# A change to a kernel

A Trainium2 kernel in Tile. Each change is traced through the code before it is run; then its result is given, and at the end why.

## The inputs

From the reference program:

~~~python
D_MODEL = 2048
BATCH = 1
SEQ = 256
DEPTH = 1
CONV_CH = D_MODEL // 2
CONV_K = 31
HEAD_DIM = 128
HEADS_PER_GROUP = 4
DILATED_GROUPS = ((128, 1), (512, 4), (2048, 16))
N_GROUPS = len(DILATED_GROUPS)
N_ATTN_HEADS = HEADS_PER_GROUP * N_GROUPS
ATTN_WIDTH = N_ATTN_HEADS * HEAD_DIM
ATTN_OUT_WIDTH = HEADS_PER_GROUP * HEAD_DIM
BAND_BLOCK = 128
OFF_Q = 2 * CONV_CH
OFF_K = OFF_Q + ATTN_WIDTH
OFF_V = OFF_K + ATTN_WIDTH
OFF_G = OFF_V + ATTN_WIDTH
IN_COLS = OFF_G + 2 * D_MODEL
PEER_HEADS = 8
PEER_NKEYS = 128
PEER_EXPERTS = PEER_NKEYS * PEER_NKEYS
PEER_TOPK = 16
PEER_QDIM = 256
PEER_HALF = PEER_QDIM // 2
PEER_CHUNK = 128
EPS = 1e-6
kernel_name = "hybrid_conv_dilatedattn_peer_adaln"
_drawn_inputs = setup_inputs
def setup_inputs(seed: int = 0) -> dict:
    key = jax.random.key(seed)
    ks = jax.random.split(key, 24)
    D, L = D_MODEL, DEPTH
    nrm = lambda k, shape, s: jax.random.normal(k, shape, jnp.float32) * s
    return {
        "x": nrm(ks[0], (BATCH, SEQ, D), 1.0),
        "c": nrm(ks[1], (BATCH, D), 1.0),
        "norm1_g": 1.0 + nrm(ks[2], (L, D), 0.02),
        "norm2_g": 1.0 + nrm(ks[3], (L, D), 0.02),
        "w_ada": nrm(ks[4], (L, D, 6 * D), 0.5 * D ** -0.5),
        "b_ada": nrm(ks[5], (L, 6 * D), 0.01),
        "w_in": nrm(ks[6], (L, D, IN_COLS), D ** -0.5),
        "conv_dw": nrm(ks[7], (L, CONV_K, CONV_CH), CONV_K ** -0.5),
        "conv_db": nrm(ks[8], (L, CONV_CH), 0.01),
        "conv_ln_g": 1.0 + nrm(ks[9], (L, CONV_CH), 0.02),
        "conv_ln_b": nrm(ks[10], (L, CONV_CH), 0.01),
        "w_conv_out": nrm(ks[11], (L, CONV_CH, D), CONV_CH ** -0.5),
        "b_conv_out": nrm(ks[12], (L, D), 0.01),
        "q_norm_g": 1.0 + nrm(ks[13], (L, N_ATTN_HEADS, HEAD_DIM), 0.02),
        "k_norm_g": 1.0 + nrm(ks[14], (L, N_ATTN_HEADS, HEAD_DIM), 0.02),
        "w_attn_o": nrm(ks[15], (L, ATTN_OUT_WIDTH, D), ATTN_OUT_WIDTH ** -0.5),
        "w_out": nrm(ks[16], (L, D, D), D ** -0.5),
        "peer_w_q": nrm(ks[17], (L, D, PEER_HEADS * PEER_QDIM), D ** -0.5),
        "peer_sub_keys": nrm(ks[18], (L, PEER_HEADS, 2, PEER_NKEYS, PEER_HALF), PEER_HALF ** -0.5),
        "peer_w_up": nrm(ks[19], (L, PEER_EXPERTS, D), D ** -0.5),
        "peer_w_down": nrm(ks[20], (L, PEER_EXPERTS, D), PEER_HEADS ** -0.5),
    }
def setup_inputs(seed=0):
    import zlib
    import numpy as np
    out = dict(_drawn_inputs(seed))
    spreads = {}
    factors = {'norm1_g': 8.0,
     'norm2_g': 22.509,
     'b_ada': 6.273,
     'conv_db': 35.296,
     'conv_ln_g': 25.219,
     'conv_ln_b': 52.955,
     'b_conv_out': 37.258,
     'q_norm_g': 8.0,
     'k_norm_g': 8.0}
    for name, (base, spread) in spreads.items():
        noise = np.random.default_rng([zlib.crc32(name.encode()), seed]).standard_normal(out[name].shape)
        drawn = base * np.exp(spread * noise) if base else spread * noise
        out[name] = __import__('jax').numpy.asarray(drawn.astype(out[name].dtype))
    for name, factor in factors.items():
        out[name] = (out[name] * factor).astype(out[name].dtype)
    return out
~~~

## The kernel

This version passes the check below. Parts that the changes do not touch are left out, as marked.

~~~python
from collections import deque
from contextlib import ExitStack
import concourse.bass as bass
import concourse.tile as tile
from concourse import mybir
from concourse._compat import with_exitstack
F32 = mybir.dt.float32
F32R = mybir.dt.float32r
BF = mybir.dt.bfloat16
I32 = mybir.dt.int32
U32 = mybir.dt.uint32
AF = mybir.ActivationFunctionType
OP = mybir.AluOpType
AX = mybir.AxisListType.X
PSUM = bass.MemoryType.PSUM
P = 128
T = 256
D = 2048
NK = D // P
ADA = 6 * D
CH = 1024
TAPS = 31
INC = 10752
OFF_Q, OFF_K, OFF_V, OFF_G = 2048, 3584, 5120, 6656
NH = 12
H8 = 8
TOPK = 16
EPS = 1e-6
NEG = -1e30
RATE = 0.75
EQ = 32
LA, LB = 3, 2
RAW_BUFS, HI_BUFS, LO_BUFS = (4, 3), 4, 3
class Unit:
    def __init__(self, load, halves):
        self.load = load
        self.halves = halves
        self.raw = None
        self.left = 0
        self.ring = 0
class Half:
    def __init__(self, mm, a=None, b=None, uses_raw_in="b", after=()):
        self.mm = mm
        self.a = a
        self.b = b
        self.rel = uses_raw_in
        self.after = list(after)
        self.pe = True
        self.hi = None
        self.lo = None
        self.unit = None
@with_exitstack
def layer_kernel(ctx, tc, x, c, norm1_g, norm2_g, w_ada, b_ada, w_in, conv_dw, conv_db, conv_ln_g,
# ... lines 54 to 57 left out
    def dap(t, off, ap):
        return bass.AP(tensor=t.tensor, offset=t.offset + off, ap=ap)
    consts = ctx.enter_context(tc.tile_pool(name="consts", bufs=1))
    main = ctx.enter_context(tc.tile_pool(name="main", bufs=1))
    dram = ctx.enter_context(tc.tile_pool(name="dram", bufs=1, space=bass.MemoryType.DRAM))
    x1_dram = dram.tile([P, 2, D], F32, name="x1_dram")
    def split_a(h, src):
        h.hi = main.tile([P, 1024], F32R, name="hi", tag="hi", bufs=HI_BUFS)
        nc.scalar.copy(h.hi, src)
    def split_b(h, src, eng):
        h.lo = main.tile([P, 1024], F32R, name="lo", tag="lo", bufs=LO_BUFS)
        eng.tensor_tensor(h.lo, src, h.hi.bitcast(F32), op=OP.subtract)
    turn = [0]
    def load_raw(ring=0):
        if ring == 0:
            return main.tile([P, 2048], F32, name="raw", tag="raw", bufs=RAW_BUFS[0])
        turn[0] += 1
        return wk.tile([P, 2048], F32, name="raw1", tag="c8" + "abc"[turn[0] % 3])
    def weight_unit(w_ap, mm, after=((), ()), pool_lo=(False, False)):
        u = Unit(None, [])
        def load():
            raw = load_raw()
            view = raw.rearrange("p (a b) -> p a b", a=4)
            if isinstance(w_ap, list):
                for i, ap in enumerate(w_ap):
                    part = view[32 * i:32 * (i + 1)] if ap.ap[0][1] == 32 else view[:, :, P * i:P * (i + 1)]
                    nc.sync.dma_start(part, ap)
            else:
                nc.sync.dma_start(view, w_ap)
            u.raw = raw
# ... lines 88 to 98 left out
    class Stream:
        def __init__(self):
            self.units = []
            self.halves = []
            self.loaded = 0
            self.na = self.nb = self.nm = 0
            self.tick = 0
            self.bg = [[], []]
            self.due = {}
            self.budget = 0.0
            self.rate = 1.2
            self.live = [0, 0]
        def add(self, u, load_before=0):
            self.units.insert(len(self.units) - load_before, u)
            u.left = len(u.halves)
            for h in u.halves:
                h.unit = u
                self.halves.append(h)
        def pump_loads(self):
            while self.loaded < len(self.units):
                u = self.units[self.loaded]
                if self.live[u.ring] == RAW_BUFS[u.ring]:
                    break
                self.live[u.ring] += 1
                u.load()
                self.loaded += 1
        def release(self, h):
            h.unit.left -= 1
            if h.unit.left == 0:
                self.live[h.unit.ring] -= 1
            self.pump_loads()
        def at(self, delay, fn):
            self.due.setdefault(self.tick + delay, []).append(fn)
        def spread(self, gen, q=0):
            self.bg[q].append([self.tick, gen])
        def step(self, q):
            item = self.bg[q][0]
            try:
                cost, delay = next(item[1])
            except StopIteration:
                self.bg[q].pop(0)
                return 0.0
            item[0] = self.tick + delay
            return cost
        def pop_bg(self):
            self.budget = min(self.budget + self.rate, 2 * self.rate)
            for q in (1, 0):
                while self.bg[q] and self.budget > 0 and self.bg[q][0][0] <= self.tick:
                    self.budget -= self.step(q)
        def finish(self, gen=None):
            for q in (0, 1):
                while self.bg[q] and (gen is None or any(i[1] is gen for i in self.bg[q])):
                    self.step(q)
        def run(self, upto=None):
            n = len(self.halves)
            end = n if upto is None else upto
            self.pump_loads()
            while self.nm < end:
                s = self.nm
                while self.na < min(s + LA + 1, n):
                    h = self.halves[self.na]
                    self.na += 1
                    if h.a:
                        h.a(h)
                        if h.rel == "a":
                            self.release(h)
                    while self.nb < self.na - (LA - LB):
                        self.emit_b()
                while self.nb < min(s + LB + 1, n):
                    self.emit_b()
                h = self.halves[s]
                if h.pe:
                    for fn in self.due.pop(self.tick, ()):
                        fn()
                h.mm(h)
                if h.rel == "m":
                    self.release(h)
                self.nm += 1
                if h.pe:
                    self.tick += 1
                for fn in reversed(h.after):
                    self.due.setdefault(self.tick, []).insert(0, fn)
                if h.pe:
                    self.pop_bg()
        def emit_b(self):
            h = self.halves[self.nb]
            self.nb += 1
            if h.b:
                h.b(h)
                if h.rel == "b":
                    self.release(h)
        def flush(self):
            while self.due:
                for fn in self.due.pop(min(self.due)):
                    fn()
    st = Stream()
    T2 = {}
    p1 = ExitStack()
    pc1 = p1.enter_context(tc.tile_pool(name="pc1", bufs=1))
    wk = p1.enter_context(tc.tile_pool(name="wk", bufs=1))
    stage = pc1.tile([P, P], F32, name="stage")
    stage2 = pc1.tile([80, P], F32, name="stage2")
    dwrow = [wk.tile([P, 512], F32, name="dwrow", tag=tag) for tag in ("yc", "bc")]
    def rows(t, off, n):
        return dap(t, off, [[P, n], [1, P]])
    def rows_perm(t, off):
        return dap(t, off, [[32, 16], [512, 4], [1, 32]])
    stage0 = pc1.tile([16, P], F32, name="stage0")
    nc.scalar.dma_start(stage0, rows(c, 0, 16))
    ident = consts.tile([P, P], F32, name="ident")
    ij = pc1.tile([P, P], I32, name="ij")
    nc.gpsimd.iota(ij, pattern=[[1, P]], base=0, channel_multiplier=-1)
    nc.vector.tensor_scalar(ident, ij, 0.0, None, op0=OP.is_equal)
    ones = consts.tile([P, P], F32, name="ones")
    nc.vector.memset(ones, 1.0)
    eps_col = consts.tile([P, 1], F32, name="eps_col")
# ... lines 215 to 223 left out
    big16 = main.tile([P, 2, D], F32, name="xin", tag="big16")
    h1 = {}
    ps0 = ExitStack()
    psz = ps0.enter_context(tc.tile_pool(name="psz0", bufs=1, space=PSUM))
    def zt(shape, name):
        return psz.tile(shape, F32, name=name, tag="z", bufs=4)
    def tt_(shape, name):
        return psz.tile(shape, F32, name=name, tag="t", bufs=4)
    cols = consts.tile([P, 112], F32, name="cols")
    cols2 = consts.tile([P, 80], F32, name="cols2")
    sc = consts.tile([P, NK], F32, name="silu_c")
    b1 = pc1.tile([P, 16], F32, name="b1")
    A1 = pc1.tile([P, NK], F32, name="A1")
    B1 = pc1.tile([P, NK], F32, name="B1")
    A2 = consts.tile([P, NK], F32, name="A2")
    B2 = consts.tile([P, NK], F32, name="B2")
    def ada_ap(col, k0):
        return dap(w_ada, k0 * P * ADA + col, [[ADA, P], [P * ADA, 4], [1, 512]])
    def ada_unit(col, k0, state, done=None, fast=True, late=False):
        u = Unit(None, [])
        u.ring = int(fast)
        def load():
            u.raw = load_raw(u.ring)
            nc.sync.dma_start(u.raw.rearrange("p (a b) -> p a b", a=4), ada_ap(col, k0))
        def mm(h):
            if k0 == 0:
                state["acc"] = (T2["pool"] if late else wk).tile([P, 2 if fast else 1, 512], F32, name="acc", tag="acc", bufs=2)
            for kk in range(4):
                k = k0 + kk
                src = u.raw[:, kk * 512:(kk + 1) * 512]
                acc = state["acc"][:, k % 2 if fast else 0]
                if fast:
                    if k < 2:
                        nc.vector.tensor_scalar(acc, src, sc[:, k:k + 1], None, op0=OP.mult)
                    else:
                        nc.vector.scalar_tensor_tensor(acc, src, sc[:, k:k + 1], acc, op0=OP.mult, op1=OP.add)
                elif k < 1:
                    nc.scalar.activation(acc, src, AF.Copy, scale=sc[:, k:k + 1])
                else:
                    nc.scalar.activation(src, src, AF.Copy, scale=sc[:, k:k + 1])
                    nc.gpsimd.tensor_tensor(acc, acc, src, op=OP.add)
            if fast and k0 == NK - 4:
                both = state["acc"]
                nc.vector.tensor_tensor(both[:, 0], both[:, 0], both[:, 1], op=OP.add)
        u.load = load
        u.halves = [Half(mm=mm, uses_raw_in="m", after=[done] if done else ())]
        h = u.halves[0]
        h.pe = False
        if not fast:
            h.a, h.mm, h.rel = mm, lambda h: None, "a"
        return u
    def col_sums(ps, acc, at, perm_cols=False):
        for j in range(4):
            nc.tensor.matmul(ps[:, at + j:at + j + 1], lhsT=acc[:, 0, j * P:(j + 1) * P], rhs=ones[:, 0:1],
                             start=True, stop=True)
    ssq = pc1.tile([P, 2], F32, name="ssq")
    rstd = pc1.tile([P, 2], F32, name="rstd")
    def rms1():
        junk = main.tile([P, 2, D], F32, name="junk", tag="hT_hi")
        for t in range(2):
            nc.scalar.activation(junk[:, t], big16[:, t], AF.Square, accum_out=ssq[:, t:t + 1])
        h1["hi"] = main.tile([P, NK, T], F32R, name="h1hi", tag="hT_hi")
        h1["lo"] = main.tile([P, NK, T], F32R, name="h1lo", tag="hT_lo")
        nc.scalar.activation(rstd, ssq, AF.Sqrt, scale=1.0 / D, bias=eps_col)
        nc.vector.reciprocal(rstd, rstd)
        for t in range(2):
            nc.vector.tensor_scalar(big16[:, t], big16[:, t], rstd[:, t:t + 1], None, op0=OP.mult)
    def h_chunk(src, k0, n, A, B, hi, lo, col_of):
        for k in range(k0, k0 + n, 2):
            pt = tt_([P, 2, T], "pt")
            for kk in range(2):
                for t in range(2):
                    nc.tensor.transpose(pt[:, kk, t * P:(t + 1) * P], col_of(src, t, k + kk), ident)
            for kk in range(2):
                q = k + kk
                tmp = wk.tile([P, 512], F32, name="htmp", tag="t2k", bufs=4)
                nc.scalar.activation(hi[:, q, :], pt[:, kk, :], AF.Identity, scale=A[:, q:q + 1], bias=B[:, q:q + 1])
                nc.vector.tensor_scalar(tmp[:, :T], pt[:, kk, :], A[:, q:q + 1], B[:, q:q + 1], op0=OP.mult, op1=OP.add)
                nc.vector.tensor_tensor(lo[:, q, :], tmp[:, :T], hi[:, q, :].bitcast(F32), op=OP.subtract)
    accs = {}
    def start_chunk(ch):
        ps = tt_([P, 8], "adaps")
        col_sums(ps, accs["s", ch]["acc"], 0)
        col_sums(ps, accs["h", ch]["acc"], 4)
        sl = slice(4 * ch, 4 * ch + 4)
        nc.vector.tensor_tensor(A1[:, sl], ps[:, 0:4], b1[:, sl], op=OP.add)
        nc.vector.tensor_tensor(A1[:, sl], A1[:, sl], cols[:, 16 + 4 * ch:20 + 4 * ch], op=OP.mult)
        nc.vector.tensor_tensor(B1[:, sl], ps[:, 4:8], cols[:, 32 + 4 * ch:36 + 4 * ch], op=OP.add)
        h_chunk(big16, 4 * ch, 4, A1, B1, h1["hi"], h1["lo"], lambda s, t, k: s[:, t, k * P:(k + 1) * P])
    def w_ap(w, ncols, k0, col):
        return dap(w, k0 * P * ncols + col, [[ncols, P], [P * ncols, 4], [1, 512]])
    def block_units(w, ncols, nk, col, act_hi, act_lo, done, ap=None, pool_lo=(False, False)):
        cell = {}
        units = []
        for k0 in range(0, nk, 4):
            def mm(n, hi, lo, k0=k0):
                if "ps" not in cell:
                    cell["ps"] = [zt([P, 512], "z") for _ in range(2)]
                for kk in range(2):
                    k = k0 + 2 * n + kk
                    first, last = k == 0, k == nk - 1
                    for t in range(2):
                        z = cell["ps"][t]
                        ah, al = act_hi(k, t), act_lo(k, t)
                        nc.tensor.matmul(z, lhsT=ah, rhs=hi[:, kk], start=first, stop=False)
                        nc.tensor.matmul(z, lhsT=ah, rhs=lo[:, kk], start=False, stop=False)
                        nc.tensor.matmul(z, lhsT=al, rhs=hi[:, kk], start=False, stop=last)
            after = ((), [lambda: done(cell["ps"])] if (done and k0 + 4 == nk) else ())
            units.append(weight_unit(ap(k0, col) if ap else w_ap(w, ncols, k0, col), mm, after, pool_lo))
        return units
    h_hi = lambda k, t: h1["hi"][:, k, t * P:(t + 1) * P]
    h_lo = lambda k, t: h1["lo"][:, k, t * P:(t + 1) * P]
    def in_block(col, done, **kw):
        return block_units(w_in, INC, NK, col, h_hi, h_lo, done, **kw)
    uT = wk.tile([P, 8, 30 + T], F32, name="uT", tag="uT")
    nc.gpsimd.memset(uT[:, :, 0:30], 0.0)
    def t2k(name, bufs=4):
        return wk.tile([P, 512], F32, name=name, tag="t2k", bufs=bufs)
    sg = {}
    def glu_gate(j):
        def done(z):
            for t in range(2):
                sg[j, t] = t2k("sg")
                nc.scalar.activation(sg[j, t], z[t], AF.Sigmoid)
        return done
    def glu(j):
        def done(z):
            for t in range(2):
                u = sg[j, t]
                nc.vector.tensor_tensor(u, z[t], u, op=OP.mult)
            def tr():
                for t in range(2):
                    pt = tt_([P, 4, P], "pu")
                    for i in range(4):
                        nc.tensor.transpose(pt[:, i, :], sg[j, t][:, i * P:(i + 1) * P], ident)
                    nc.scalar.copy(uT[:, 4 * j:4 * j + 4, 30 + t * P:30 + (t + 1) * P], pt)
                st.at(1, lambda: st.spread(conv(j)))
            st.at(2, tr)
        return done
    pq = ExitStack()
    pqp = pq.enter_context(tc.tile_pool(name="pq", bufs=1))
    vv = pqp.tile([P, 2, NH * P], F32, name="vv")
    qk = {(w, b): pqp.tile([P, 2 * 512], F32, name=f"{w}{b}") for w in "qk" for b in range(3)}
    oT = {}
    def head_T(w, h):
        return qk[w, h // 4].rearrange("p (h t) -> p h t", h=4)[:, h % 4]
    def qk_done(w, b, gcol):
        z = qk[w, b].rearrange("p (t c) -> p t c", t=2)
        qn = []
        for t in range(2):
            sq = t2k("sq")
            ss = pc1.tile([P, 4], F32, name="ss", tag="ss", bufs=4)
# ... lines 376 to 383 left out
        def tr():
            for t in range(2):
                pt = tt_([P, 4, P], "pqk")
                for i in range(4):
                    nc.tensor.transpose(pt[:, i, :], qn[t][:, i * P:(i + 1) * P], ident)
                g = cols2[:, gcol + 4 * b:gcol + 4 * b + 4]
                nc.vector.tensor_tensor(qk[w, b].rearrange("p (h t) -> p h t", h=4)[:, :, t * P:(t + 1) * P], pt,
                                        g[:, :, None].to_broadcast([P, 4, P]), op=OP.mult)
        st.at(2, tr)
    def part_unit(dst, col, ch, done=None, pool_lo=(True, True)):
        cell = {}
        def mm(n, hi, lo):
            if n == 0:
                cell["ps"] = [tt_([P, 512], "zv") for _ in range(2)]
            for t in range(2):
                z = cell["ps"][t]
                for kk in range(2):
                    k = 4 * ch + 2 * n + kk
                    nc.tensor.matmul(z, lhsT=h_hi(k, t), rhs=hi[:, kk], start=n == 0 and kk == 0, stop=False)
                    nc.tensor.matmul(z, lhsT=h_hi(k, t), rhs=lo[:, kk], start=False, stop=False)
                    nc.tensor.matmul(z, lhsT=h_lo(k, t), rhs=hi[:, kk], start=False, stop=n == 1 and kk == 1)
        def part_done():
            for t in range(2):
                if ch == 0:
                    nc.scalar.copy(dst[t], cell["ps"][t])
                else:
                    nc.vector.tensor_tensor(dst[t], cell["ps"][t], dst[t], op=OP.add)
            if done and ch == 3:
                done()
        return weight_unit(w_ap(w_in, INC, 4 * ch, col), mm, ((), [part_done]), pool_lo)
    def qk_unit(w, b, ch):
        col = OFF_Q if w == "q" else OFF_K
        return part_unit([qk[w, b][:, t * 512:(t + 1) * 512] for t in range(2)], col + b * 512, ch,
                         lambda: qk_done(w, b, 0 if w == "q" else 12))
    def v_unit(b, ch):
        return part_unit([vv[:, t, b * 512:(b + 1) * 512] for t in range(2)], OFF_V + b * 512, ch)
    first = [(CH, glu_gate(0)), (0, glu(0))]
    blocks = {col: in_block(col, done, pool_lo=(True, True)) for col, done in first}
    def ada_start(ch):
        s_state, h_state = {}, {}
        accs["s", ch], accs["h", ch] = s_state, h_state
        us = [ada_unit(D + ch * 512, k0, s_state) for k0 in range(0, NK, 4)]
        us += [ada_unit(ch * 512, k0, h_state) for k0 in range(0, NK, 4)]
        last = us[-1].halves[0]
        last.mm = lambda h, old=last.mm: (old(h), start_chunk(ch))
        return us
# ... lines 430 to 434 left out
    for ch in range(4):
# ... lines 436 to 439 left out
        ws = [ks[0], vs[0], ks[1], vs[1], ks[2], vs[2], qs[0], gs[0], qs[1], gs[1], qs[2]]
        for n, w in enumerate(ws):
            st.add(w, 3 if n == 0 else 0)
            m = len(ws) - 1
# ... lines 444 to 461 left out
    def small_1():
        pst = tt_([P, 112], "pst")
        nc.tensor.transpose(pst, stage[0:112, :], ident[0:112, 0:112])
        nc.vector.tensor_copy(cols, pst)
        nc.vector.tensor_scalar(b1, cols[:, 48:64], 1.0, None, op0=OP.add)
    dw = pc1.tile([P, 8, TAPS], F32, name="dw")
    masks = pc1.tile([P, 3, T], F32, name="masks")
    def small_2():
# ... lines 470 to 477 left out
        dist = wk.tile([P, T], I32, name="dist", tag="t2k", bufs=4)
        dmod = wk.tile([P, T], I32, name="dmod", tag="t2k", bufs=4)
        caus = wk.tile([P, T], F32, name="caus", tag="t2k", bufs=4)
# ... lines 481 to 490 left out
    gate_col = [consts.tile([P, NK], F32, name=f"gate_col{i}") for i in range(2)]
    def ada_rest(col, done, late=False):
        state = {}
        us = [ada_unit(col, k0, state, fast=False, late=late) for k0 in range(0, NK, 4)]
        us[-1].halves[0].after.append(lambda: st.at(3 if late else 5, lambda: done(state["acc"])))
        return us
    def gate_done(which, ch):
        def done(acc):
            ps = T2["ps"].tile([P, 8], F32, name="gateps2", tag="m", bufs=2) if which else tt_([P, 8], "gateps")
            col_sums(ps, acc, 0)
            nc.vector.tensor_tensor(gate_col[which][:, 4 * ch:4 * ch + 4], ps[:, 0:4],
                                    gate_b[which][:, 4 * ch:4 * ch + 4], op=OP.add)
        return done
    def mod2_done(dst, bias_at, ch):
        rows32 = slice(32 * ch, 32 * ch + 32)
        def done(acc):
            ps = tt_([P, NK], "mod2ps")
            for j in range(NK):
                nc.tensor.matmul(ps[rows32, j:j + 1], lhsT=acc[:, 0, 32 * j:32 * j + 32], rhs=ones[:, 0:1],
                                 start=True, stop=True)
            nc.vector.tensor_tensor(dst[rows32, :], ps[rows32, :], cols[rows32, bias_at:bias_at + 16], op=OP.add)
        return done
# ... lines 513 to 522 left out
    def add_units(us, ada_rate=0.0):
        for u in us:
            st.add(u)
            ada_turn[0] += ada_rate
            while ada_turn[0] >= 1.0 and ada_list:
                ada_turn[0] -= 1.0
                st.add(ada_list.pop())
    u2 = {}
    def conv(part):
        if part == 0:
            u2["uc"] = wk.tile([P, 8, T], F32, name="uc", tag="c8a")
# ... lines 534 to 543 left out
    def layer_norm():
        uc = u2["uc"]
        uf = uc.rearrange("p c t -> p (c t)")
        mean = wk.tile([P, T], F32, name="mean", tag="ln", bufs=2)
        ps = tt_([P, T], "lnps")
# ... lines 549 to 552 left out
        sq = wk.tile([P, 8, T], F32, name="sqc", tag="c8b")
        nc.scalar.activation(sq.rearrange("p c t -> p (c t)"), uf, AF.Square)
        yield 2.8, 3
        ps = tt_([P, T], "lnps")
        for i in range(8):
            nc.tensor.matmul(ps, lhsT=ones, rhs=sq[:, i], start=i == 0, stop=i == 7)
        rs = wk.tile([P, T], F32, name="rs", tag="ln", bufs=2)
        nc.scalar.activation(rs, ps, AF.Sqrt, scale=1.0 / CH, bias=eps_col)
# ... lines 561 to 565 left out
        u2["hi"] = wk.tile([P, 8, T], F32R, name="u2hi", tag="c8c")
        nc.scalar.copy(u2["hi"].rearrange("p c t -> p (c t)"), uf)
        yield 0.0, 1
        u2["lo"] = wk.tile([P, 8, T], F32R, name="u2lo", tag="c8b")
        nc.vector.tensor_tensor(u2["lo"], uc, u2["hi"].bitcast(F32), op=OP.subtract)
        yield 2.2, 0
    def attention():
        oT["t"] = wk.tile([P, 2, 4, T], F32R, name="oT", tag="c8c")
        oT_hi, oT_lo = oT["t"][:, 0], oT["t"][:, 1]
        for s in range(4):
            for t in range(2):
# ... lines 577 to 590 left out
                at = wk.tile([P, 2048], F32, name="att", tag="c8b")
                S = at[:, 0:3 * kw].rearrange("p (g k) -> p g k", g=3)
                col = pc1.tile([P, 4], F32, name="acol", tag="acol", bufs=2)
# ... lines 594 to 604 left out
                for i0 in range(0, n, 4):
                    m = min(4, n - i0)
                    pt = tt_([P, 4, P], "patt")
                    for i in range(m):
# ... lines 609 to 621 left out
    def gate_b_done(n):
        def done(z):
            if n == 0:
                merged["t"] = main.tile([P, 2, D], F32, name="merged", tag="big16")
            for t in range(2):
                nc.scalar.activation(merged["t"][:, t, n * 512:(n + 1) * 512], z[t], AF.Sigmoid)
        return done
    def attn_o_done(n):
        def done(z):
            for t in range(2):
                m = merged["t"][:, t, n * 512:(n + 1) * 512]
                nc.vector.tensor_tensor(m, z[t], m, op=OP.mult)
            if n == 3:
                st.spread(layer_norm())
        return done
    sga = {}
    def gate_a_done(n):
        def done(z):
            for t in range(2):
                sga[n, t] = t2k("sga")
                nc.scalar.activation(sga[n, t], z[t], AF.Sigmoid)
        return done
    bias_bc = []
    def load_bias(n):
        bias_bc.append(wk.tile([P, 512], F32, name="bc", tag="bc"))
        nc.gpsimd.dma_start(bias_bc[-1], dap(b_conv_out, n * 512, [[0, P], [1, 512]]))
    mT = {}
    def conv_out_done(n):
        def done(z):
# ... lines 651 to 655 left out
            for t in range(2):
                m = merged["t"][:, t, n * 512:(n + 1) * 512]
                tmp = wk.tile([P, 512], F32, name="yc", tag="yc")
# ... lines 659 to 661 left out
            def tr():
                for k in range(4 * n, 4 * n + 4, 2):
                    pt = tt_([P, 2, T], "pm")
                    for kk in range(2):
                        for t in range(2):
                            nc.tensor.transpose(pt[:, kk, t * P:(t + 1) * P],
                                                merged["t"][:, t, (k + kk) * P:(k + kk + 1) * P], ident)
                    nc.scalar.copy(mT["hi"][:, k:k + 2, :], pt)
                    nc.vector.tensor_tensor(mT["lo"][:, k:k + 2, :], pt, mT["hi"][:, k:k + 2, :].bitcast(F32),
                                            op=OP.subtract)
                if n == 3:
                    load_x1()
# ... lines 674 to 677 left out
    def open_pm():
        pq.close()
        pmp = pm.enter_context(tc.tile_pool(name="pm", bufs=1))
        mT["hi"] = pmp.tile([P, NK, T], F32R, name="mThi")
        mT["lo"] = pmp.tile([P, NK, T], F32R, name="mTlo")
    def row_bcast(dst, col, tmp_of, ps_of):
        for k0 in range(0, NK, 4):
            ps = ps_of()
            tmp = tmp_of()
            for i in range(4):
                nc.vector.tensor_scalar(tmp[:, i * P:(i + 1) * P], ident, col[:, k0 + i:k0 + i + 1], None, op0=OP.mult)
            nc.tensor.matmul(ps, lhsT=ones, rhs=tmp, start=True, stop=True)
            nc.scalar.copy(dst[:, k0 * P:(k0 + 4) * P], ps)
            yield 0.6, 1
    ssq2 = pc1.tile([P, 2, 4], F32, name="ssq2")
    def load_x1():
        x1c["t"] = main.tile([P, 2, D], F32, name="x1", tag="big16")
        for t in range(2):
            nc.gpsimd.dma_start(x1c["t"][:, t], x[0, t * P:(t + 1) * P, :])
    def out_ap(k0, n):
        return [dap(w_out, k0 * P * D + 512 * i + P * n, [[D, P], [P * D, 4], [1, P]]) for i in range(4)]
    def out_done(n):
        view = lambda v: v.rearrange("p (i j l) -> p j i l", i=4, j=4)
        of_row = lambda v: v.rearrange("p (i n j l) -> p n j i l", i=4, n=4, j=4)[:, n]
        def done(z):
            og = []
            for t in range(2):
# ... lines 705 to 708 left out
                junk = wk.tile([P, 512], F32, name="junk2", tag="yc")
# ... lines 710 to 712 left out
            if n == 0:
                for i in range(2):
                    x1c[i] = wk.tile([P, 8, T], F32, name="x1T", tag="c8" + "bc"[i])
            def tr():
                for m in range(2):
                    pt = tt_([P, 2, T], "px")
                    for kk in range(2):
                        for t in range(2):
                            nc.tensor.transpose(pt[:, kk, t * P:(t + 1) * P],
                                                og[t][:, (2 * m + kk) * P:(2 * m + kk + 1) * P], ident)
                    at = 4 * (n % 2) + 2 * m
                    nc.scalar.copy(x1c[n // 2][:, at:at + 2, :], pt)
# ... lines 725 to 758 left out
    def h2_start():
        nc.vector.tensor_scalar(A2, A2, 1.0, None, op0=OP.add)
        nc.vector.tensor_tensor(A2, A2, cols[:, 64:80], op=OP.mult)
    def h2():
        r2 = pc1.tile([P, 2], F32, name="r2")
# ... lines 764 to 767 left out
        diag = wk.tile([P, T], F32, name="diag", tag="ln", bufs=2)
# ... lines 769 to 772 left out
        rr = wk.tile([P, T], F32, name="rrow", tag="ln", bufs=2)
        nc.scalar.copy(rr, pr)
        qh["hi"] = main.tile([P, NK, T], F32R, name="h2hi", tag="hT_hi")
        qh["lo"] = main.tile([P, NK, T], F32R, name="h2lo", tag="hT_lo")
        def chunks(q):
            tmp = t2k("h2t").rearrange("p (c t) -> p c t", c=2)
            for c in range(2):
                nc.vector.scalar_tensor_tensor(tmp[:, c], x1c[(q + c) // 8][:, (q + c) % 8, :], A2[:, q + c:q + c + 1], rr,
                                               op0=OP.mult, op1=OP.mult)
            for c in range(2):
                nc.scalar.activation(qh["hi"][:, q + c, :], tmp[:, c], AF.Identity, bias=B2[:, q + c:q + c + 1])
            for c in range(2):
                nc.vector.scalar_tensor_tensor(qh["lo"][:, q + c, :], tmp[:, c], B2[:, q + c:q + c + 1],
                                               qh["hi"][:, q + c, :].bitcast(F32), op0=OP.add, op1=OP.subtract)
# ... lines 787 to 792 left out
        T2["ps"] = p2.enter_context(tc.tile_pool(name="psq", bufs=1, space=PSUM))
        T2["psy"] = p2.enter_context(tc.tile_pool(name="psy", bufs=1, space=PSUM))
        def rest():
            pm.close()
            p1.close()
            open_p2()
        st.at(6, rest)
    def open_p2():
        pool = p2.enter_context(tc.tile_pool(name="p2", bufs=1))
        T2["pool"] = pool
        CB[:] = [pool.tile([P, EQ * T], F32, name=f"C{i}") for i in range(2)]
# ... lines 804 to 807 left out
        it = pool.tile([P, P, 8], BF, name="iota_rep")
        nc.gpsimd.iota(it, pattern=[[1, P], [0, 8]], base=0, channel_multiplier=0, allow_small_or_imprecise_dtypes=True)
        T2["iota"] = it
        T2["e1T"] = pool.tile([P, T], BF, name="e1T")
        T2["e2T"] = pool.tile([P, T], BF, name="e2T")
        T2["gp"] = pool.tile([P, 3, T], BF, name="gp")
    def keys_t():
        for a0 in range(0, 16, 4):
            pt = T2["ps"].tile([P, 4, P], F32, name="kt", tag="m", bufs=2)
            for a in range(4):
                nc.tensor.transpose(pt[:, a, :], T2["keys"][:, (a0 + a) * P:(a0 + a + 1) * P], ident)
            nc.scalar.copy(T2["keysT"][:, a0 * P:(a0 + 4) * P], pt)
    def q_units(n):
        cell = {}
        units = []
        for j0 in range(0, NK, 4):
            def mm(half, hi, lo, j0=j0):
                if "ps" not in cell:
                    cell["ps"] = [T2["ps"].tile([P, 2, T], F32, name="qp", tag="qp", bufs=2) if n % 2 == 0 else
                                  T2["psy"].tile([P, 2, T], F32, name="qp", tag=f"y{i}0") for i in range(2)]
                for kk in range(2):
                    j = j0 + 2 * half + kk
                    for a in range(4):
                        z = cell["ps"][a // 2][:, a % 2, :]
                        wh, wl = hi[:, kk, a * P:(a + 1) * P], lo[:, kk, a * P:(a + 1) * P]
                        nc.tensor.matmul(z, lhsT=wh, rhs=qh["hi"][:, j, :], start=j == 0 and a % 2 == 0, stop=False,
                                         skip_group_check=True)
                        nc.tensor.matmul(z, lhsT=wh, rhs=qh["lo"][:, j, :], start=False, stop=False,
                                         skip_group_check=True)
                        nc.tensor.matmul(z, lhsT=wl, rhs=qh["hi"][:, j, :], start=False, stop=j == NK - 1,
                                         skip_group_check=True)
            aps = [dap(peer_w_q, (512 * i + 32 * j0) * D + n * 512, [[D, 32], [32 * D, 4], [1, 512]])
                   for i in range(4)]
            after = ((), [lambda: q_done(n, cell["ps"])] if j0 == NK - 4 else ())
            units.append(weight_unit(aps, mm, after))
        return units
    def q_done(n, ps):
# ... lines 845 to 850 left out
        def scores():
            for t in range(2):
                pt = T2["ps"].tile([P, 4, P], F32, name="sps", tag="m", bufs=2)
                for a in range(4):
                    nc.tensor.matmul(pt[:, a, :], lhsT=qpT[:, 4 * n + a, t * P:(t + 1) * P],
                                     rhs=T2["keysT"][:, (4 * n + a) * P:(4 * n + a + 1) * P], start=True, stop=True)
                nc.scalar.copy(scr[:, t * 2048 + n * 512:t * 2048 + (n + 1) * 512], pt.rearrange("p a n -> p (a n)"))
            st.spread(topk_keys(n))
            if n == 3:
                st.spread(topk_gen)
        st.at(3, scores)
    def top16(rows_, cost):
        for n in (0, 8):
            for vals, idx, src in rows_:
                nc.vector.max(vals[:, n:n + 8], src)
            for vals, idx, src in rows_:
                nc.vector.max_index(idx[:, n:n + 8], vals[:, n:n + 8], src)
            yield 4 * cost, 0
            if n == 0:
                for vals, idx, src in rows_:
                    nc.vector.match_replace(out=src, in_to_replace=vals[:, 0:8], in_values=src, imm_value=NEG)
    tk = {}
    def topk_keys(n):
        scr = T2["scr"]
        for t in range(2):
            if n == 0:
                both = T2["pool"].tile([P, 1, 512], F32, name="vals", tag="acc", bufs=2)[:, 0]
                tk["vals", t] = both[:, 0:256].rearrange("p (g a) -> p g a", a=TOPK)
                tk["idx", t] = both[:, 256:512].bitcast(U32).rearrange("p (g a) -> p g a", a=TOPK)
            vals, idx = tk["vals", t], tk["idx", t]
            s = scr[:, t * 2048:(t + 1) * 2048]
            for a in range(4 * n, 4 * n + 4, 2):
                yield from top16([(vals[:, b], idx[:, b], s[:, b * P:(b + 1) * P]) for b in (a, a + 1)], 0.26)
    def topk():
        scr = T2["scr"]
        small, big = (T2["pool"].tile([P, 768], F32, name=f"small{i}", tag="ohg", bufs=2) for i in range(2))
# ... lines 887 to 897 left out
        for t in range(2):
# ... lines 899 to 929 left out
            pt = T2["ps"].tile([P, 3, P], F32, name="eT", tag="m", bufs=2)
# ... lines 931 to 944 left out
    C = {}
    CB = []
    def up_unit(q, r, pool_lo):
        e1 = q * EQ + r
        u = Unit(None, [])
        cell = {}
        def load():
            u.raw = load_raw()
            for g in range(4):
                nc.sync.dma_start(u.raw[:, g * 512:(g + 1) * 512],
                                  dap(peer_w_up, (e1 * P + g * 32) * D, [[512, 4], [D, 32], [1, 512]]))
        u.load = load
        for n in range(2):
            h = Half(mm=None, uses_raw_in="a")
            def a(h, n=n):
                wt = T2["pool"].tile([P, 8, 4, 32], F32, name="wt", tag="wt", bufs=2)
                nc.vector.transpose(wt.rearrange("p j g a -> p g j a"),
                                    u.raw.rearrange("p (g j a) -> p g j a", g=4, a=32)[:, :, n * 8:(n + 1) * 8, :])
                cell[n] = wt.rearrange("p j g a -> p (j g a)")
                split_a(h, cell[n])
            def b(h, n=n):
                split_b(h, cell[n], nc.gpsimd if pool_lo(r, n) else nc.vector)
            def mm(h, n=n):
                if n == 0 and r % 2 == 0:
                    C["ps"] = T2["ps"].tile([P, 2, T], F32, name="aps", tag="qp", bufs=2)
                z = C["ps"][:, r % 2, :]
                hi, lo = (v.rearrange("p (j e) -> p j e", j=8) for v in (h.hi, h.lo))
                for jj in range(8):
                    j = 8 * n + jj
                    nc.tensor.matmul(z, lhsT=hi[:, jj], rhs=qh["hi"][:, j, :], start=j == 0, stop=False)
                    nc.tensor.matmul(z, lhsT=hi[:, jj], rhs=qh["lo"][:, j, :], start=False, stop=False)
                    nc.tensor.matmul(z, lhsT=lo[:, jj], rhs=qh["hi"][:, j, :], start=False, stop=j == NK - 1)
            h.a, h.b, h.mm = a, b, mm
            if n == 1 and r % 2 == 1:
                h.after = [lambda: up_done(q, r - 1, C["ps"])]
            u.halves.append(h)
        return u
    NT = 8
    late = []
    def c_row(q, r, n=1):
        if q < 3:
            return CB[q % 2][:, r * T:(r + n) * T]
        return CB[1].rearrange("p (b e t) -> p e b t", e=EQ, t=NT)[:, r:r + n]
    def up_done(q, r, ps):
# ... lines 989 to 991 left out
        if q == 1:
            if r == 0:
                C["H"] = main.tile([P, 16, T], F32, name="H", tag="big16")
            h = C["H"][:, r % 16:r % 16 + 2].rearrange("p r t -> p (r t)")
            weigh(r - 14)
        else:
            h = T2["pool"].tile([P, 768], F32, name="hrow", tag="ohg", bufs=2)[:, 0:512]
# ... lines 999 to 1001 left out
        def times():
            c = c_row(q, r, 2)
            nc.vector.tensor_tensor(c, c, h, op=OP.mult)
# ... lines 1005 to 1007 left out
    def weigh(upto):
        while late and late[0][0] < upto:
            late.pop(0)[1]()
    def weigh_some():
        while late:
            weigh(late[0][0] + 2)
            yield 0.6, 0
    def gate_c(p):
        nb = T // NT
        state = {}
        def build(b):
            ts = slice(b * NT, (b + 1) * NT)
            o2 = T2["pool"].tile([P, P, NT], BF, name="oh2", tag="oh2", bufs=2)
            nc.vector.tensor_tensor(o2, T2["iota"], T2["e2T"][:, None, ts].to_broadcast([P, P, NT]), op=OP.is_equal)
            o1 = T2["pool"].tile([P, 2 * EQ, NT], BF, name="oh1", tag="oh1", bufs=1)
            nc.vector.tensor_tensor(o1, T2["iota"][:, 2 * p * EQ:2 * (p + 1) * EQ, :],
                                    T2["e1T"][:, None, ts].to_broadcast([P, 2 * EQ, NT]), op=OP.is_equal)
            og = T2["pool"].tile([P, 3, 2 * EQ, NT], BF, name="ohg", tag="ohg", bufs=2)
            nc.vector.tensor_tensor(og, o1[:, None].to_broadcast([P, 3, 2 * EQ, NT]),
                                    T2["gp"][:, :, None, ts].to_broadcast([P, 3, 2 * EQ, NT]), op=OP.mult)
            state["o", b] = o2, og
        def product(b):
            o2, og = state.pop(("o", b))
            ps = T2["ps"].tile([P, 2 * EQ, NT], F32, name="gps", tag="m", bufs=2)
            for t in range(NT):
                for i in range(3):
                    nc.tensor.matmul(ps[:, :, t], lhsT=o2[:, :, t], rhs=og[:, i, :, t], start=i == 0, stop=i == 2)
            state["p", b] = ps
        def apply(b):
            ps = state.pop(("p", b))
            cv = CB[0].rearrange("p (e t) -> p e t", e=EQ)[:, :, b * NT:(b + 1) * NT]
            nc.vector.tensor_tensor(cv, ps[:, 0:EQ], cv, op=OP.mult)
            if p == 0:
                cv = CB[1].rearrange("p (e t) -> p e t", e=EQ)[:, :, b * NT:(b + 1) * NT]
            else:
                cv = CB[1][:, b * T:(b + 1) * T].rearrange("p (e t) -> p e t", e=EQ)
            nc.scalar.copy(cv, ps[:, EQ:2 * EQ])
        for b in range(nb + 2):
            if 0 <= b - 2 < nb:
                apply(b - 2)
            if b < nb:
                build(b)
            if 0 <= b - 1 < nb:
                product(b - 1)
            yield
    gates = [gate_c(p) for p in range(2)]
    def gate_step(p):
        next(gates[p], None)
    def finish_gate(p):
        for _ in gates[p]:
            pass
    Y = {}
    def row_views(v, q, rr):
        if q < 3:
            return v, c_row(q, rr)
        return v.rearrange("p (b t) -> p b t", t=NT), c_row(q, rr)[:, 0]
    def down_unit(q, d, r):
        u = Unit(None, [])
        e1 = q * EQ + r
        def load():
            u.raw = load_raw()
            nc.sync.dma_start(u.raw.rearrange("p (e n) -> p e n", e=2),
                              dap(peer_w_down, e1 * P * D + d * 1024, [[D, P], [P * D, 2], [1, 1024]]))
        u.load = load
        for n in range(2):
            rr = r + n
            h = Half(mm=None)
            def a(h, rr=rr, n=n):
                if rr == 0 and d == 0:
                    if q % 2 == 0:
                        finish_gate(q // 2)
                    else:
                        weigh(EQ)
                split_a(h, u.raw[:, n * 1024:(n + 1) * 1024])
            def b(h, rr=rr, n=n):
                h.ch = T2["pool"].tile([P, T], F32R, name="cch", tag="cch", bufs=3)
                nc.scalar.copy(*row_views(h.ch, q, rr))
                split_b(h, u.raw[:, n * 1024:(n + 1) * 1024], nc.gpsimd if d == 1 and (q == 1 or n == 0) else nc.vector)
                h.cl = T2["pool"].tile([P, T], F32R, name="ccl", tag="ccl", bufs=3)
                cl, row = row_views(h.cl, q, rr)
                ch, _ = row_views(h.ch.bitcast(F32), q, rr)
                nc.vector.tensor_tensor(cl, row, ch, op=OP.subtract)
            def mm(h, rr=rr):
                if rr == 0:
                    Y["ps"] = [[T2["psy"].tile([P, 512], F32, name=f"y{t}{c}", tag=f"y{t}{c}") for c in range(2)]
                               for t in range(2)]
                first, last = rr == 0, rr == EQ - 1
                for t in range(2):
                    z = Y["ps"][t]
                    ch, cl = h.ch[:, t * P:(t + 1) * P], h.cl[:, t * P:(t + 1) * P]
                    cols_ = lambda w, c: w[:, c * 512:(c + 1) * 512]
                    for c in range(2):
                        nc.tensor.matmul(z[c], lhsT=ch, rhs=cols_(h.hi, c), start=first, stop=False)
                        nc.tensor.matmul(z[c], lhsT=ch, rhs=cols_(h.lo, c), start=False, stop=False)
                    for c in range(2):
                        nc.tensor.matmul(z[c], lhsT=cl, rhs=cols_(h.hi, c), start=False, stop=last)
            h.a, h.b, h.mm = a, b, mm
            if rr == EQ - 1:
                h.after = [lambda: y_done(q, d, Y["ps"])]
            u.halves.append(h)
        return u
    def y_done(q, d, ps):
        if q == 0 and d == 0:
            weigh(EQ)
            Y["acc"] = main.tile([P, 2, D], F32, name="y", tag="big16")
        for t in range(2):
            for c in range(2):
                cs = slice(d * 1024 + c * 512, d * 1024 + (c + 1) * 512)
                y = Y["acc"][:, t, cs]
                if q == 0:
                    nc.scalar.copy(y, ps[t][c])
                elif q < 3:
                    nc.vector.tensor_tensor(y, ps[t][c], y, op=OP.add)
                else:
                    fin = T2["pool"].tile([P, 1024], F32, name="fin", tag="wt", bufs=2)[:, 0:512]
                    nc.vector.tensor_tensor(fin, ps[t][c], Y["g2"][:, cs], op=OP.mult)
                    nc.vector.tensor_tensor(fin, fin, y, op=OP.add)
                    nc.sync.dma_start(out[0, t * P:(t + 1) * P, cs], fin)
    def final_prep():
        x1 = main.tile([P, 2, D], F32, name="x1b", tag="hT_hi")
        nc.gpsimd.dma_start(x1, x1_dram)
        Y["g2"] = main.tile([P, 2, D], F32, name="g2bc", tag="hT_lo")[:, 0]
        tmp_of = lambda: T2["pool"].tile([P, 1024], F32, name="rb", tag="wt", bufs=2)[:, 0:512]
        ps_of = lambda: T2["ps"].tile([P, 512], F32, name="rbp", tag="m", bufs=2)
        yield from row_bcast(Y["g2"], gate_col[1], tmp_of, ps_of)
        Y["x1"] = x1
        yield 0.0, 4
    def final_mix(d):
        for t in range(2):
            cs = slice(d * 1024, (d + 1) * 1024)
            y = Y["acc"][:, t, cs]
            nc.vector.tensor_tensor(y, y, Y["g2"][:, cs], op=OP.mult)
            yv = y.rearrange("p (i j l) -> p i j l", i=2, j=NK)
            nc.vector.tensor_tensor(yv, yv, Y["x1"][:, t].rearrange("p (j i l) -> p i j l", i=4, j=NK)[:, 2 * d:2 * d + 2],
                                    op=OP.add)
            yield 2.2, 0
    assert not ada_list
    for n in range(4):
        add_units(q_units(n))
    mark_up = len(st.halves)
    busy = lambda r, n: True
    some = lambda r, n: n == 1 and r % 2 == 1
    add_units([up_unit(0, r, busy) for r in range(EQ)])
    mark_up1 = len(st.halves)
    nsolo = 18
    solo = [up_unit(1, r, busy) for r in range(nsolo)]
    for u in solo:
        for h in u.halves:
            h.after.append(lambda: gate_step(0))
    solo[-1].halves[-1].after.append(lambda: st.spread(weigh_some()))
    add_units(solo)
    marks = []
    ada_turn[0] = 0.0
    ada_list[:] = [u for ch in range(4) for u in ada_rest(5 * D + ch * 512, gate_done(1, ch), late=True)][::-1]
    for q in range(4):
        if q < 3:
            ups = [up_unit(q + 1, r, some) for r in range(nsolo if q == 0 else 0, EQ)]
        else:
            ups = []
        downs = [down_unit(q, 0, r) for r in range(0, EQ, 2)]
        nu, nd = len(ups), len(downs)
        seq = sorted([((i + 0.5) / nu, 0, i) for i in range(nu)] + [((i + 0.5) / nd, 1, i) for i in range(nd)])
        for _, kind, i in seq:
            add_units([downs[i] if kind else ups[i]], 0.25)
        assert q < 1 or not ada_list
        m1 = len(st.halves)
        downs = [down_unit(q, 1, r) for r in range(0, EQ, 2)]
        if q == 1:
            for u in downs:
                for h in u.halves:
                    h.after.append(lambda: gate_step(1))
        add_units(downs)
        marks.append((m1, len(st.halves)))
    st.run(n_start)
    load_bias(0)
    attn_gen = attention()
    st.at(4, lambda: st.spread(attn_gen, 1))
    st.rate = 1.8
    st.run(mark_attn)
    st.finish(attn_gen)
    st.run(mark_conv)
    st.finish()
    st.rate = 1.2
    st.run(mark_out)
    st.flush()
    mT["g1"] = wk.tile([P, D], F32, name="g1bc", tag="c8a")
    st.spread(row_bcast(mT["g1"], gate_col[0], lambda: t2k("rb"), lambda: tt_([P, 512], "rbp")))
    st.run(mark_h2)
    st.flush()
    st.finish()
    h2_start()
    h2()
    st.run(mark_up)
    st.rate = 1.7
    st.flush()
    st.run(mark_up1)
    st.flush()
    st.finish(topk_gen)
    for q in range(4):
        st.run(marks[q][0])
        if q < 3:
            st.flush()
        if q == 2:
            st.spread(final_prep())
            st.spread(final_mix(0))
        if q == 3:
            st.spread(final_mix(1))
        st.run(marks[q][1])
        st.rate = 1.2
    st.flush()
    p2.close()
_INS = ['x', 'c', 'norm1_g', 'norm2_g', 'w_ada', 'b_ada', 'w_in', 'conv_dw', 'conv_db', 'conv_ln_g',
        'conv_ln_b', 'w_conv_out', 'b_conv_out', 'q_norm_g', 'k_norm_g', 'w_attn_o', 'w_out',
        'peer_w_q', 'peer_sub_keys', 'peer_w_up', 'peer_w_down']
_OUTS = [((1, T, D), 'float32')]
def kernel(**inputs):
    import numpy as _np
    import concourse.bacc as _bacc
    import concourse.tile as _tile
    from concourse import mybir as _mybir
    from concourse.bass_utils import run_bass_kernel_spmd as _run
    nc = _bacc.Bacc("TRN2", target_bir_lowering=False, num_devices=1)
    arrays, args = {}, []
    for name in _INS:
        a = _np.ascontiguousarray(inputs[name])
        arrays[f"in_{name}_dram"] = a
        args.append(nc.dram_tensor(f"in_{name}_dram", a.shape, _mybir.dt.from_np(a.dtype), kind="ExternalInput").ap())
    for i, (shape, dtype) in enumerate(_OUTS):
        dt = _mybir.dt.from_np(_np.dtype(dtype))
        args.append(nc.dram_tensor(f"out_{i}_dram", shape, dt, kind="ExternalOutput").ap())
# ... lines 1238 to 1243 left out
~~~

## The check

Each version is built for the chip and then run in the instruction-level simulator with its race detector on. The run must end, and the outputs must be finite and agree with the reference within bounds. A version can fail by a data race, a semaphore race, a deadlock, NaN or inf, wrong values, a read of memory that it has not written, or a refusal by the build. The simulator fills memory that was never written with NaN and refuses most reads of bytes that still belong to an earlier tile. Tile gives a tile its slot at its first write; tiles of one tag take their slots in the order in which the code first writes them, while other ready work may be reordered; a deadlock over slots is found when the kernel is built.

## Change 1, to the kernel above

~~~diff
--- before.py
+++ after.py
@@ -155,6 +155,8 @@
             self.pump_loads()
             while self.nm < end:
                 s = self.nm
+                while self.nb < min(s + LB + 1, self.na):
+                    self.emit_b()
                 while self.na < min(s + LA + 1, n):
                     h = self.halves[self.na]
                     self.na += 1
@@ -1089,8 +1091,12 @@
                 nc.vector.tensor_tensor(cl, row, ch, op=OP.subtract)
             def mm(h, rr=rr):
                 if rr == 0:
-                    Y["ps"] = [[T2["psy"].tile([P, 512], F32, name=f"y{t}{c}", tag=f"y{t}{c}") for c in range(2)]
-                               for t in range(2)]
+                    if d == 0 or q == 1:
+                        Y["ps"] = [[T2["psy"].tile([P, 512], F32, name=f"y{t}{c}", tag=f"y{t}{c}") for c in range(2)]
+                                   for t in range(2)]
+                    else:
+                        Y["ps"] = [[T2["ps"].tile([P, 512], F32, name=f"z{t}{c}", tag=tag, bufs=2) for c in range(2)]
+                                   for t, tag in enumerate(("qp", "m"))]
                 first, last = rr == 0, rr == EQ - 1
                 for t in range(2):
                     z = Y["ps"][t]
@@ -1114,8 +1120,10 @@
             for c in range(2):
                 cs = slice(d * 1024 + c * 512, d * 1024 + (c + 1) * 512)
                 y = Y["acc"][:, t, cs]
-                if q == 0:
+                if q == 0 and c == 0:
                     nc.scalar.copy(y, ps[t][c])
+                elif q == 0:
+                    nc.vector.tensor_copy(y, ps[t][c])
                 elif q < 3:
                     nc.vector.tensor_tensor(y, ps[t][c], y, op=OP.add)
                 else:
@@ -1146,7 +1154,7 @@
         add_units(q_units(n))
     mark_up = len(st.halves)
     busy = lambda r, n: True
-    some = lambda r, n: n == 1 and r % 2 == 1
+    some = lambda r, n: False
     add_units([up_unit(0, r, busy) for r in range(EQ)])
     mark_up1 = len(st.halves)
     nsolo = 18
@@ -1166,7 +1174,7 @@
             ups = []
         downs = [down_unit(q, 0, r) for r in range(0, EQ, 2)]
         nu, nd = len(ups), len(downs)
-        seq = sorted([((i + 0.5) / nu, 0, i) for i in range(nu)] + [((i + 0.5) / nd, 1, i) for i in range(nd)])
+        seq = sorted([((i + 0.5) / nu, 0, i) for i in range(nu)] + [(i / nd, 1, i) for i in range(nd)])
         for _, kind, i in seq:
             add_units([downs[i] if kind else ups[i]], 0.25)
         assert q < 1 or not ada_list
@@ -1204,14 +1212,12 @@
     st.flush()
     st.finish(topk_gen)
     for q in range(4):
+        if q == 3:
+            for gen in (final_prep(), final_mix(0), final_mix(1)):
+                st.spread(gen)
         st.run(marks[q][0])
         if q < 3:
             st.flush()
-        if q == 2:
-            st.spread(final_prep())
-            st.spread(final_mix(0))
-        if q == 3:
-            st.spread(final_mix(1))
         st.run(marks[q][1])
         st.rate = 1.2
     st.flush()
~~~

### Trace

**Step 1. The diff.**
- `run`: a catch-up loop calls `emit_b` before the next `a`. It touches tags `hi`, `lo`, `wt`, `cch`, `ccl`, `raw`.
- `down_unit.mm`: for `d == 1` and `q != 1`, the four accumulators use `T2["ps"]` tags `qp` and `m` (two slots each) instead of `y00..y11`.
- `y_done`: for q=0, c=1 the PSUM copy moves to VectorE.
- `some`: every `lo` split of the interleaved up units goes to VectorE.
- `seq`: down keys become `i / nd`.
- The final generators are all spread before q=3.

**Step 2. The run loop.** At steady step s, `na = s+3` and `nb = s+2`. The new loop emits b(s+2), then a(s+3). Formerly a(s+3) came first. `lo` holds s, s+1, s+2: three slots. `hi` holds s..s+3: four slots. `wt` for s+2 is read before s+3 writes its own. The bound `self.na` keeps any b from preceding its a. A release on "b" may call `load` earlier, but `h.unit.left == 0` still requires every raw reader to have been emitted.

**Step 3. Does the first down unit of q=2 overwrite rows still to be read?** Key 0 puts it directly behind q=1, d=1. Its `a` is emitted with mm 29 of that phase and calls `finish_gate(1)`, whose `apply(31)` writes `CB[1][:, 31*T:32*T]`. The reader is b of rr=31, at index s+2, and it now comes first through the new loop. Earlier rows: apply(b) comes at gate step b+2, after row b was copied to `h.ch` and `h.cl`. The matmuls read only those copies. The added loop closes this. CB[0] must hold all of q=2's activations; those ups end at `marks[1][0]`, followed by `st.flush()`.

**Step 4. New PSUM tags.** Each tile is [128,512] fp32, 2048 bytes, one bank. `qp` gives z00, z01; `m` gives z10, z11. With rr=0 each bank's first matmul has `start=True`, and one group owns each bank.
- q=0, d=1: `aps` for r=30 is read by `up_done`, run by the flush at `marks[0][0]`. `gps` of gate 0 was applied in `finish_gate(0)`.
- q=1, d=1: gate 1's `product` takes `m`, and this phase stays on `psy`.
- q=2, d=1: gate 1 is finished, ups of q=3 are flushed.
- q=3, d=1: `rbp` tiles of `row_bcast` are short-lived, copied out in the same trip.

Late gate columns also use `m`. Their units enter only through the interleaved phases, at 0.25 per unit: 30 units in q=0 give 7, and the remaining 9 of 16 need 36 of q=1's 48. The flushes close their pending callbacks before d=1. On return, `y_done(0,1)` sits in `due` and is popped before q=1's first mm, so old readers precede new writers.

**Step 5. The new sort for q=0.** nu=14 (r=18..31), nd=16. Old final keys: up 13.5/14=0.964, down 15.5/16=0.969. New: up r=30 at 0.893, last down at 15/16=0.9375, up r=31 at 0.964. So the last down half (rr=31) precedes up unit 31. Its `after` puts `y_done(0,0)` in `due` for the next tick, popped before the mm of up 31, n=0.

There `weigh(EQ)` runs, and `Y["acc"]` gets its first writes under tag `big16`, pool `main`, one slot. Afterwards `up_done(1, 30, ...)` takes `C["H"][:, 14:16]`, a tile of the same tag. Code order now has H accessed after y's first write.

**Step 6. Does that close a cycle?** y's first copy needs H released. H's release waits for the write in `up_done(1,30)` and for its `times()`, the latter presumably run by `weigh(EQ)` at a of q=1's first down half (the append to `late` is in left-out lines of `up_done`). Trace what these need: up 31's matmuls need `raw`, `wt`, `hi`, `lo` and the `aps` bank taken at up 30; none needs y. `times` needs H and CB[1] rows 30, 31; none needs y.

Between them lies q=0, d=1. Had it stayed on `psy` (one slot per tag), its first matmul would wait for `y_done(0,0)` to drain the banks, which waits for H. The down halves would stall behind that through `hi`, `lo`, `cch`. With `qp` and `m`, that phase needs no y copy to proceed: `aps` of r=28 and r=30 are drained into H, and the `m` banks are free.

The next need for `psy` is q=1, d=0, rr=0 mm, at code position after the `a` that calls `weigh(EQ)`. That `times` is VectorE work with no dependence on the stalled copies. Blocked copies sit on ScalarE and VectorE, but other ready work may be ordered before them. No data or slot cycle appears, provided the scheduler passes over a blocked first write. This is a real risk, not a certain fault.

**Step 7. Values in that window.** y does not overlap H in time, since the slot passes on only after H's accessors. CB[1] rows 30 and 31 get `times` before b of q=1 reads them, because a precedes b. In H, rows 14:16 (r=14) were weighed long before r=30.

**Step 8. q=1 and q=2 sorting.** The last up now follows the last down (31.5/32 against 15/16). Y["acc"] already exists, and up_done(2,30), up_done(3,30) run by the flush. Up q=2 writes CB[0] only after q=0's d=1 b calls; up q=3 uses CB[1] after `finish_gate(1)`. For q=0 the down unit was first before too (0.031 against 0.036), so `finish_gate(0)` keeps its place.

**Step 9. Final generators.** They are spread before q=3. `y_done(2,1)` is due at the next pe half and popped before `pop_bg`. `final_prep` overwrites `hT_hi` and `hT_lo`, whose last readers are the ups of q=3, all issued in the q=2 phase. Costs: 2.4 + 4.4 + 4.4 = 11.2, at 1.2 per tick about ten ticks plus delays, within 32 halves. Thus `final_mix(0)` precedes `y_done(3,0)` and `final_mix(1)` precedes `y_done(3,1)`. `Y["g2"]` is written inside `final_prep`, ahead of both in the queue.

**Step 10. Engines.** VectorE reads PSUM fp32 and writes SBUF fp32, legal by the PSUM access table of the Trainium skill. `lambda r, n: False` selects `nc.vector`, also legal for the subtract.

**Step 11. Weighing.** The PSUM reuse is closed by the flushes and the q=1 exception, the CB[1] overlap by the catch-up loop. The riskiest access is H at r=30 after y's first write in `big16`. A deadlock would need work that waits on y before `times`; the bank change removes the `psy` wait there. The forecast is a pass, with a slot deadlock as the main alternative.

Verdict before the run: it passes the check (chance of passing: 60 in 100).

### Result

The version deadlocked.

~~~text
DeadlockException: Deadlock detected!
Tile y_13684 (needed by I-13685, InstTensorCopy from kernel.py::1124) is waiting for a slot of tag 'big16' of pool 'main' (bufs=1); all of that tag's slots are held by H_10032.
Tile raw_13719 (needed by I-13720, InstDMACopy from kernel.py::1071) is waiting for a slot of tag 'raw' (without tag= or offset=, a tile's tag is its name) of pool 'main' (bufs=4); all of that tag's slots are held by raw_13524, raw_13549, raw_13628, raw_13640.
Tile z01_13757 (needed by I-13762, InstMatmult from kernel.py::1106) is waiting for a slot of tag 'qp' of pool 'psq' (bufs=2); all of that tag's slots are held by aps_13565, z00_13756.
If the tiles on a line above must be live at the same time, raise bufs= for their tag or give some of them another tag.
  line 1244, in kernel: with _tile.TileContext(nc) as tc:
~~~

## Trying a fix

Step 5 names the inversion and step 6 the slot deadlock. `y_13684`, at the scalar copy on line 1124, waits for `H_10032`; `aps_13565`, which keeps `z01_13757` waiting in `qp`, is drained by `up_done(1, 30)`, likely behind that copy. All H accesses must precede y's first write: keep q=0's old key.

~~~diff
--- before.py
+++ after.py
@@ -1175,5 +1175,5 @@
         downs = [down_unit(q, 0, r) for r in range(0, EQ, 2)]
         nu, nd = len(ups), len(downs)
-        seq = sorted([((i + 0.5) / nu, 0, i) for i in range(nu)] + [(i / nd, 1, i) for i in range(nd)])
+        seq = sorted([((i + 0.5) / nu, 0, i) for i in range(nu)] + [((i + 0.5 * (q == 0)) / nd, 1, i) for i in range(nd)])
         for _, kind, i in seq:
             add_units([downs[i] if kind else ups[i]], 0.25)
~~~

With q=0 the last down key is 0.969 against 0.964 for up 31, so `up_done(1, 30)` precedes `y_done(0, 0)`, whose `weigh(EQ)` then issues the last read of H before y's first write. The `aps` bank is drained before z01 asks for it. The other passes keep the new order, since they do not use H. The remaining risk is a second fault in the moved PSUM tags, the final generators or the `CB[1]` handover; unit counts and space are unchanged. Chance of passing: 86 in 100.

The patched version passed the check.

The run confirms that q=0's old down keys remove the deadlock, and with it the waits in `raw` and `qp`; it was not made on a chip. That the drain of `aps_13565` stood behind the copy rests on left-out lines and is not shown. That `up_done` puts `times()` into `late`, on which the fix also relies, rests on left-out lines too. The patch cures the fault and gives up the new interleaving in q=0 only. Each remaining hunk passed only together with the others.

## Why change 1 failed

A tile that takes over the only slot of a tag waits for the last access of the old one, deferred callbacks included. This rests on the settled Tile behaviour and the message. Before the change, up unit 31 preceded q=0's last down unit, so `up_done(1, 30, ...)` had queued its `times()` before `y_done(0, 0)` called `weigh(EQ)` and first wrote `Y["acc"]`. With the new keys `y_done(0, 0)` comes first, so the last write and read of H are written after a copy that waits for H's slot.

On a chip. The build stops while the instructions are being ordered, so no program exists and nothing reaches a chip.

The trace in hindsight. Step 5 found the real place: "Code order now has H accessed after y's first write." Step 6 closed it wrongly with "No data or slot cycle appears, provided the scheduler passes over a blocked first write." It assumed, unchecked, that H's later accesses and all of the d=1 phase could be ordered past the stalled copy. It also counted `aps` of r=30 as "drained into H", though its drain is written after y's first write; with the accumulators in `qp`, that became another wait.

The single slot of `big16`, the `weigh(EQ)` directly before `Y["acc"]`, and the next `weigh(EQ)` only in q=1's `a` showed beforehand that H outlived y's first write. Step 7's "y does not overlap H in time" restated what the slot demands, not what the order provides.

Step 4 miscounted: after 30 units `ada_turn` has summed to 7.5, so reaching 16 takes 34 more units, not 36. The conclusion there stands.

Step 8 says that in q=1 and q=2 the last up "now follows" the last down. It did so before the change too: 31.5/32 = 0.984 against 15.5/16 = 0.969. Only in q=0 did the new keys reverse the order of the last two units.

To carry over. When a change reorders interleaved work units, compare the sort keys of the last units, and check that every access to the old tile whose slot a new tile takes, deferred callbacks included, is written before the new tile's first write or can go ahead while that write waits.
